# A hybrid transformer block: gated linear, sparse, memory and expert layers

A Trainium2 kernel in raw Bass, and a series of changes to it. Each change is traced through the code, then its result is given.

The sync engine streams weight tiles through a `ring` of four slots. The scalar engine makes a leading part of each half tile in `WH`, the vector engine puts the remainder in `WL`, and the tensor engine multiplies both; `split` and `used` count these units. Each output chunk `c` accumulates in one of two pairs of `ps` banks, chosen by `c % 2`, and its reader raises `pair_free[c % 2]` so that the chunk two later may write there. The chunks serve in turn the gated linear layer, the feed-forward layer, sparse attention, memory attention and the expert queries. At the end the pool engine gathers table rows into eight slots of `rows` by the indices in `STG`, and the vector engine consumes them in order, counting each in `rows_used`.

## The inputs

The reference program's inputs, by name, type and shape:

~~~text
x: float32 [1, 256, 2048]
norm_g: float32 [1, 2, 2048]
gla_w_in: float32 [1, 2048, 6160]
gla_w_a2: float32 [1, 16, 1024]
gla_b_a: float32 [1, 1024]
gla_g_norm: float32 [1, 512]
gla_w_out: float32 [1, 2048, 2048]
pool_w: float32 [0, 4, 512, 512]
pool_scale: float32 [0, 2048]
diff_w_in: float32 [0, 2048, 6144]
diff_q_gain: float32 [0, 128]
diff_k_gain: float32 [0, 128]
diff_lambda: float32 [0, 4, 128]
diff_sub_gain: float32 [0, 256]
diff_w_out: float32 [0, 2048, 2048]
rel_bias: float32 [32, 16]
ffn_w_gu: float32 [1, 2048, 11264]
ffn_w_down: float32 [1, 5632, 2048]
mem_2: float32 [1, 256, 2048]
t5_table_2: float32 [32, 8]
norm_mix_2: float32 [1, 2048]
w_in_2: float32 [1, 2048, 5656]
cmp_pos_k_2: float32 [1, 32, 128]
cmp_w1_k_2: float32 [1, 4096, 128]
cmp_w2_k_2: float32 [1, 128, 128]
cmp_pos_v_2: float32 [1, 32, 128]
cmp_w1_v_2: float32 [1, 4096, 128]
cmp_w2_v_2: float32 [1, 128, 128]
w_out_2: float32 [1, 2048, 2048]
norm_mem_q_2: float32 [1, 2048]
norm_mem_kv_2: float32 [1, 2048]
w_mem_q_2: float32 [1, 2048, 512]
w_mem_k_2: float32 [1, 2048, 512]
w_mem_v_2: float32 [1, 2048, 512]
w_mem_o_2: float32 [1, 512, 2048]
norm_ffn_2: float32 [1, 2048]
peer_w_q_2: float32 [1, 2048, 2048]
peer_sub_keys_2: float32 [1, 8, 2, 128, 128]
peer_u_2: float32 [1, 16384, 2048]
peer_v_2: float32 [1, 16384, 2048]
norm_final_2: float32 [2048]
~~~

## The kernel

This version passes the check below. Parts that the changes do not touch are left out, as marked.

~~~python
import math
from contextlib import ExitStack
import numpy as np
import concourse.bass as bass
from concourse import mybir
P = 128
D = 2048
KD = D // P
TOK = 256
TT = TOK // P
GLA_H, GLA_DK, GLA_DV, GLA_RANK = 4, D // 2, D, 16
FFN = ((8 * D + 3 * 256 - 1) // (3 * 256)) * 256
NSA_H, NSA_G, SB_H, DH = 8, 2, 8, 128
NSA_R = NSA_H // NSA_G
CMP_LEN, CMP_STRIDE = 32, 16
N_CMP = (TOK - CMP_LEN) // CMP_STRIDE + 1
BUCKETS, MAX_DIST = 32, 128
MEM_H, N_MEM = 4, 256
PEER_H, PEER_K, PEER_KEYS = 8, 16, 128
PEER_E = PEER_H * PEER_K
NEG = -1e30
EPS = 1e-6
ATT_SCALE = DH ** -0.5
GLA_SCALE = (GLA_DK // GLA_H) ** -0.5
LEVELS = [64, 32, 16, 8, 4, 2, 1]
SB_START, SB_END = 16512, 229368
CH = 512
TILE = 2048
RING = 4
UNIT = TILE // 2
UNITS = 4
ROWS = 8
T_GLA_IN = 0
T_GLA_OUT = T_GLA_IN + 48
T_GU = T_GLA_OUT + 16
N_GU = 2 * FFN // CH
T_DOWN = T_GU + 4 * N_GU
N_DOWN = FFN // P
T_IN2 = T_DOWN + N_DOWN
T_CMP = T_IN2 + 44
T_OUT2 = T_CMP + 4
T_MEM = T_OUT2 + 16
T_MEMO = T_MEM + 12
T_PQ = T_MEMO + 4
N_TILES = T_PQ + 16
C_ID, C_ONE = 0, 128
C_AFTER = 256
C_SB = C_AFTER + 128
C_CV = C_SB + 384
C_I16 = C_CV + 32
N_KEPT = C_I16 + 16
C_DIAG = N_KEPT
C_LVL = C_DIAG + 128
C_OH = C_LVL + 128 * len(LEVELS)
N_CONST = C_OH + 512
W_G0, W_G1, W_GMIX, W_GMQ, W_GMKV, W_GFFN = 0, 16, 32, 48, 64, 80
W_BA, W_GN = 96, 104
W_GATE = 112
W_POS = W_GATE + 384
W_W2 = W_POS + 64
W_TAB = W_W2 + 256
W_KEPT = W_TAB + 8
W_ALR = W_KEPT
W_A2 = W_ALR + 256
N_PAR = W_A2 + 1024
def shape_constants():
    c = np.zeros((P, N_CONST), np.float32)
    i = np.arange(P)
    s, t = i[:, None], i[None, :]
    c[:, C_ID:C_ID + P] = np.eye(P)
    c[:, C_ONE:C_ONE + P] = 1
# ... lines 72 to 88 left out
    c[:, C_I16:C_I16 + 16] = np.arange(16)
    return c
def gelu(ch, V, ALU, dve, sem, x, tmp, poly, tanh):
    ch.link(V.tensor_tensor(tmp, x, x, ALU.mult))
    ch.link(V.tensor_scalar(tmp, tmp, 0.044715, 1.0, ALU.mult, ALU.add))
    ch.mark(V.tensor_tensor(tmp, tmp, x, ALU.mult), poly)
    dve.wait_ge(sem(tanh), 1)
# ... lines 96 to 100 left out
        ch.post(V.max_index(i[:, 0:8], v[:, 0:8], s))
        ch.post(V.match_replace(s2, v[:, 0:8], s, -3.0e38))
    ch.join()
    for s, s2, v, i in rows:
        ch.post(V.max(v[:, 8:16], s2))
    ch.join()
    for s, s2, v, i in rows:
        ch.post(V.max_index(i[:, 8:16], v[:, 8:16], s2))
    ch.join()
def hybrid_block(nc, stream, par, consts, xT, memT, subk, gfin_row, u_tab, v_tab, bias_scratch, bias_rows, out):
    f32, u32 = mybir.dt.float32, mybir.dt.uint32
    ALU = mybir.AluOpType
    ACT = mybir.ActivationFunctionType
    X = mybir.AxisListType.X
    with ExitStack() as ctx:
        def sb(name, shape, dt=f32):
            return ctx.enter_context(nc.sbuf_tensor(name, shape, dt))
        sems = {}
        def sem(name):
            if name not in sems:
                sems[name] = ctx.enter_context(nc.semaphore(name))
            return sems[name]
        f32r = mybir.dt.float32r
        at = SB_START
        def place(name, shape, dt=f32, at=at):
            return nc.alloc_sbuf_tensor_at(name, shape, dt, offset=at), at + 4 * int(np.prod(shape[1:]))
        rows, _ = place("rows", [P, ROWS, D])
        ring, at = place("ring", [P, RING, TILE], at=at)
        WH, at = place("WH", [P, UNITS, UNIT], f32r, at)
        WL, at = place("WL", [P, UNITS, UNIT], f32r, at)
        XT, at = place("XT", [P, KD, TOK], at=at)
        XR, _ = place("XR", [P, TT, D], at=at)
# ... lines 133 to 137 left out
        ps = ctx.enter_context(nc.psum_tensor("ps", [P, 8, 512], f32))
        N_ARENA = (SB_END - at) // 4
        ARENA_AT = at
        arena, _ = place("arena", [P, N_ARENA], at=at)
        def split_views(name, at, tiles):
            h, b = place(name + "_h", [P, tiles, TOK], f32r, ARENA_AT + 4 * at)
            l, b = place(name + "_l", [P, tiles, TOK], f32r, b)
            return h, l, (b - ARENA_AT) // 4
        def take(at, *shape, parts=P):
            n = int(np.prod(shape))
            assert at + n <= N_ARENA, (at, n)
            v = arena[0:parts, at:at + n]
            names = "abcd"[:len(shape)]
            if len(shape) > 1:
                v = v.rearrange(f"p ({' '.join(names)}) -> p {' '.join(names)}",
                                **{k: s for k, s in zip(names[1:], shape[1:])})
            return v, at + n
        ident, ones = CO[:, C_ID:C_ID + P], CO[:, C_ONE:C_ONE + P]
        QK, a = take(0, 16, TOK)
# ... lines 157 to 160 left out
        RS = XT
        SC, a = take(a, GLA_H, 3, P)
        TMP, a = take(a, 8, P)
        AT, _ = take(a - 8 * P, TOK, parts=GLA_RANK)
        GC, a = take(a, N_CONST - N_KEPT)
        GP, a = take(a, N_PAR - W_KEPT)
        QP, KP = QPK[:, 0:8, :], QPK[:, 8:16, :]
# ... lines 168 to 181 left out
        BIAS = [BIAS0, BIAS1]
        BLK, _ = take(a, 2, CMP_LEN, 2 * N_CMP)
# ... lines 184 to 192 left out
        PTCS = [PTC0, PTC1]
# ... lines 194 to 199 left out
        MNH, MNL, _ = split_views("MN", a, KD)
# ... lines 201 to 228 left out
        XN = XR
        JUNK = S2.rearrange("p a b -> p (a b)")
        GROW = SS.rearrange("p a b -> p (a b)")
        FIN = HN
# ... lines 233 to 237 left out
        TI, BI, BH, IDU, STG = (v.bitcast(u32) for v in (TI, BI, BH, IDU, STG))
# ... lines 239 to 244 left out
        NORMS = {
# ... lines 246 to 249 left out
        ACT_SQUARES = {"norm0": [0, 1], "norm1": [0, 1, 2], "norm2": [2, 0, 1], "memn": [0, 1], "norm3": [0, 1, 2], "norm4": [0, 1, 2]}
        DVE_SQUARES = {"norm0": [2, 3], "norm1": [3], "norm2": [3], "memn": [2, 3], "norm3": [3], "norm4": [3]}
        def wait_norm(eng, step, name):
            eng.wait_ge(sem(step + "_ready"), NORMS[step].index(name) + 1)
        def wait_square(eng, name, g):
            for side, groups in (("act", ACT_SQUARES), ("dve", DVE_SQUARES)):
                if g in groups[name]:
                    before = sum(len(groups[m]) for m in NORMS["sums"][:NORMS["sums"].index(name)])
                    eng.wait_ge(sem(f"squares_{side}"), before + groups[name].index(g) + 1)
        def norm_group(name, g):
            return 4 * NORMS["sums"].index(name) + g + 1
        class Chain:
            def __init__(self, eng, name):
                self.eng, self.sem, self.n, self.off = eng, sem(name), 0, 0
            def post(self, ins):
                self.n += 1
                ins.then_inc(self.sem, 1)
            def join(self):
                self.eng.wait_ge(self.sem, self.off + self.n)
            def link(self, ins):
                self.post(ins)
                self.join()
            def mark(self, ins, name):
                self.link(ins)
                self.eng.sem_inc(sem(name), 1)
        def half_tile(t, at):
            return t[:, at % UNITS, :]
        def raw_half(u):
            return ring[:, u // 2 % RING, (u % 2) * UNIT:(u % 2 + 1) * UNIT]
        def split_hi(act, u, i=0):
            if u % 2 == 0:
                act.wait_ge(full[u // 2 % RING], 16 * (u // 2 // RING + 1) + i * 32)
            if u >= UNITS:
                act.wait_ge(used, i * 16 + (u - UNITS + 1))
                act.wait_ge(sem("params_in"), 32)
            nc.scalar.activation(half_tile(WH, u), raw_half(u), ACT.Copy).then_inc(hi_done, 1)
        def split_lo(dve, u, i=0):
            dve.wait_ge(hi_done, i * 16 + (u + 1))
            dve.wait_ge(sem("params_in"), 32)
            nc.vector.tensor_tensor(half_tile(WL, u), raw_half(u), half_tile(WH, u).bitcast(f32), ALU.subtract).then_inc(split, 1)
        class Splitter:
            def __init__(self, eng, step):
                self.eng, self.step, self.next = eng, step, 0
            def until(self, tiles):
                while self.next < min(2 * tiles + UNITS, 2 * n_all):
                    self.step(self.eng, self.next)
                    self.next += 1
        n_all = N_TILES
        chunk_of = {}
        n = 0
        for name, count in (("gla", 12), ("gla_out", 4), ("gu", N_GU), ("in2", 11), ("out2", 4),
                            ("mem", 3), ("memo", 4), ("pq", 4)):
            chunk_of[name] = n
            n += count
        def pair(c):
            return ps[:, 2 * (c % 2):2 * (c % 2) + 2, :]
        def pair_sub(c):
            return pair(c).rearrange("p b (s t) -> p (b s) t", t=TOK)
        block = ctx.enter_context(nc.Block())
        @block.sync
        def _(sp):
            sp.dma_start(XT[:, :, :], xT).then_inc(sem("x_in"), 16)
            sp.dma_start(CO[:, :], consts[:, 0:N_KEPT]).then_inc(sem("consts_in"), 16)
            sp.dma_start(GC, consts[:, N_KEPT:N_CONST]).then_inc(sem("consts_in"), 16)
            sp.dma_start(PA[:, :], par[:, 0:W_KEPT]).then_inc(sem("params_in"), 16)
            sp.dma_start(GP, par[:, W_KEPT:N_PAR]).then_inc(sem("params_in"), 16)
            for s in range(RING):
                sp.dma_start(ring[:, s, :], stream[s]).then_inc(full[s], 16)
            with sp.Fori(1, n_all // RING) as i:
                for s in range(RING):
                    sp.wait_ge(split, i * (2 * RING) + 2 * (s + 1 - RING))
                    sp.dma_start(ring[:, s, :], stream[bass.ds(i * RING + s, 1)].rearrange("a p n -> (a p) n")).then_inc(full[s], 16)
            sp.wait_ge(sem("final_ready"), 1)
            sp.dma_start(out, FIN[:, :, :]).then_inc(sem("out_written"), 16)
            sp.wait_ge(sem("out_written"), 16)
        @block.tensor
        def _(pe):
            mm = nc.tensor.matmul
            def three(o, pairs, start, stop):
                for n, (l, r) in enumerate(pairs):
                    last = mm(o, l, r, start=start and n == 0, stop=stop and n == 2)
                return last
            def chunk(c, t, rhs, form, tiles=4, i=0, i_pair=0, ready=None):
                xh, xl = rhs
                if c >= 2 or not isinstance(i, int):
                    pe.wait_ge(pair_free[c % 2], c // 2 + i_pair)
                for u in range(2 * t, 2 * (t + tiles)):
                    if ready and u % 2 == 0:
                        name, count = ready
                        pe.wait_ge(sem(name), count + (u // 2 - t))
                    pe.wait_ge(split, i * 16 + (u + 1))
                    wh, wl = (half_tile(w, u).rearrange("p (k n) -> p k n", k=2) for w in (WH, WL))
                    for k in range(2):
                        kt = 2 * (u - 2 * t) + k
                        first, end = kt == 0, kt == 4 * tiles - 1
                        if form == "T":
                            o = pair_sub(c)
                            for s in range(4):
                                h, l = wh[:, k, s * P:(s + 1) * P], wl[:, k, s * P:(s + 1) * P]
                                last = three(o[:, s, :], ((h, xh[:, kt, :]), (h, xl[:, kt, :]), (l, xh[:, kt, :])),
                                             start=first and s % 2 == 0, stop=end and s % 2 == 1)
                        else:
                            o = pair(c)
                            for s in range(TT):
                                h, l = xh[:, kt, s * P:(s + 1) * P], xl[:, kt, s * P:(s + 1) * P]
                                last = three(o[:, s, :], ((h, wh[:, k, :]), (h, wl[:, k, :]), (l, wh[:, k, :])),
                                             start=first, stop=end)
                    last.then_inc(used, 1)
            def chunks(c, t, count, rhs, form, ready):
                with pe.Fori(0, count // 2) as i:
                    for j in range(2):
                        chunk(c + j, t + 4 * j, rhs, form, i=i, i_pair=i, ready=ready)
            def square_sum(name, src, groups, bank=4):
                order = (ACT_SQUARES[name] + DVE_SQUARES[name])
                for g in groups:
                    wait_square(pe, name, g)
                    for k in range(4):
                        last = mm(ps[:, bank, 0:TOK], ones, src[:, 4 * g + k, :], start=g == order[0] and k == 0,
                                  stop=g == order[3] and k == 3)
                if groups[-1] == order[3]:
                    last.then_inc(sem("sums_ready"), 1)
            XX = (HH, HL)
# ... lines 372 to 429 left out
                              start=j == 0, stop=j == 3)
            last.then_inc(sem("gla_o_summed"), 1)
            for n in range(4):
                chunk(chunk_of["gla_out"] + n, T_GLA_OUT + 4 * n, XX, "T", ready=("gla_y_split", 1))
                if n:
                    square_sum("norm1", SQ1, [n - 1])
            square_sum("norm1", SQ1, [3])
            chunks(chunk_of["gu"], T_GU, N_GU, XX, "T", ("norm_split", norm_group("norm1", 0)))
            c = chunk_of["in2"]
            pe.wait_ge(pair_free[0], c // 2)
            pe.wait_ge(pair_free[1], c // 2)
            pe.wait_ge(sem("ffn_act_ready"), N_GU)
            allo = ps[:, :, :].rearrange("p b (s t) -> p (b s) t", t=TOK)
            def down(j, i=0, first=False, end=False):
                if j % 4 == 0:
                    pe.wait_ge(sem("ffn_act_split"), i * 2 + (j // 4 + 1))
                for u in range(2 * (T_DOWN + j), 2 * (T_DOWN + j) + 2):
                    pe.wait_ge(split, i * 16 + (u + 1))
                    for m in range(8):
                        s = 8 * (u % 2) + m
                        h, l = half_tile(WH, u)[:, m * P:(m + 1) * P], half_tile(WL, u)[:, m * P:(m + 1) * P]
                        xh, xl = HH[:, j % 8, :], HL[:, j % 8, :]
                        last = three(allo[:, s, :], ((h, xh), (h, xl), (l, xh)),
                                     start=first and s % 2 == 0, stop=end and s % 2 == 1)
                    last.then_inc(used, 1)
            for j in range(8):
# ... lines 456 to 459 left out
            for j in range(N_DOWN // 8 * 8, N_DOWN):
                down(j, end=j == N_DOWN - 1)
            square_sum("norm2", SQ2, [2, 0, 1, 3])
            for n, form in enumerate("TTTTNTTTTNN"):
                chunk(c + n, T_IN2 + 4 * n, XX, form, ready=("norm_split", norm_group("norm2", 0)))
            for tt in range(TT):
                for k in range(KD):
# ... lines 467 to 484 left out
            last.then_inc(sem("cmp_out"), 1)
            pe.wait_ge(sem("cmp_out_read"), 1)
            pe.wait_ge(sem("gates_ready"), 1)
            for tt in range(TT):
                for h in range(NSA_H):
                    g = h // NSA_R
                    last = mm(ps[:, 4 + tt, h * 16:h * 16 + N_CMP], QN[:, h, tt * P:(tt + 1) * P],
                              GE[:, 1, g * N_CMP:(g + 1) * N_CMP], start=True, stop=True)
                last.then_inc(sem("cmp_logits"), 1)
            pe.wait_ge(pair_free[0], (c + 11 + 1) // 2)
            pe.wait_ge(pair_free[1], (c + 11) // 2)
            def nsa_logits(n):
                g, b, tt = n // 4, n // 2 % 2, n % 2
                keys = (tt + 1) * P
                if n >= 2:
                    pe.wait_ge(sem("nsa_logits_read"), n - 1)
                elif n == 1:
                    pe.wait_ge(sem("cmp_logits_read"), 2)
                for r in range(NSA_R):
                    o = ps[:, 2 + 2 * (n % 2) + r // 2, (r % 2) * TOK:(r % 2) * TOK + keys]
                    last = mm(o, QN[:, NSA_R * g + r, tt * P:(tt + 1) * P], KSW[:, 2 * b + g, 0:keys],
                              start=True, stop=True)
                last.then_inc(sem("nsa_logits"), 1)
            def nsa_transposes(n):
                tt = n % 2
                pe.wait_ge(sem("nsa_p"), n + 1)
                pe.wait_ge(sem("transposes_read"), n + 4)
                for st in range(tt + 1):
                    for r in range(NSA_R):
                        last = nc.tensor.transpose(ps[:, 6 + st, r * P:(r + 1) * P], L[:, n % 2, r, st * P:(st + 1) * P], ident)
                last.then_inc(sem("transposes"), 1)
            def cmp_transposes(g, tt):
                n = 2 * g + tt
                pe.wait_ge(sem("cmp_p"), tt + 1)
                if n >= 2:
                    pe.wait_ge(sem("transposes_read"), n - 1)
                for r in range(NSA_R):
                    last = nc.tensor.transpose(ps[0:N_CMP, 6 + n % 2, r * P:(r + 1) * P], PC[:, tt, NSA_R * g + r, :], ident)
                last.then_inc(sem("transposes"), 1)
# ... lines 524 to 574 left out
            for n in range(4):
                chunk(c + n, T_OUT2 + 4 * n, XX, "T")
                if n == 0:
                    square_sum("memn", SQ3, [0, 1, 2, 3])
                if n >= 2:
                    square_sum("norm3", SQ3, [n - 2], bank=5)
            c = chunk_of["mem"]
            chunk(c, T_MEM, (MNH, MNL), "T", ready=("norm_split", norm_group("memn", 0)))
            square_sum("norm3", SQ3, [2, 3], bank=5)
            chunk(c + 1, T_MEM + 4, (MNH, MNL), "N")
            chunk(c + 2, T_MEM + 8, XX, "T", ready=("norm_split", norm_group("norm3", 0)))
            pe.wait_ge(sem("mem_qk_ready"), 2)
            pe.wait_ge(sem("mem_v_ready"), 1)
            for tt in range(TT):
                for h in range(MEM_H):
                    last = mm(ps[:, 4 + 2 * tt + h // 2, (h % 2) * N_MEM:(h % 2 + 1) * N_MEM],
                              MQ[:, h, tt * P:(tt + 1) * P], MK[:, h, :], start=True, stop=True)
                last.then_inc(sem("mem_logits"), 1)
            pe.wait_ge(pair_free[0], (c + 3 + 1) // 2)
            pe.wait_ge(pair_free[1], (c + 3) // 2)
            for tt in range(TT):
                pe.wait_ge(sem("mem_p"), tt + 1)
                for st in range(2):
                    for h in range(MEM_H):
                        last = nc.tensor.transpose(ps[:, 2 * tt + st, h * P:(h + 1) * P], ME[:, tt, h, st * P:(st + 1) * P], ident)
                last.then_inc(sem("mem_transposes"), 1)
            pe.wait_ge(sem("mem_pt"), 2)
            for h in range(MEM_H):
                o = ps[:, 4 + h // 2, (h % 2) * TOK:(h % 2 + 1) * TOK]
# ... lines 604 to 611 left out
            c = chunk_of["pq"]
            chunks(c, T_PQ, 4, XX, "T", ("norm_split", norm_group("norm4", 0)))
            pe.wait_ge(sem("pq_ready"), 4)
            pe.wait_ge(sem("subkeys_in"), 16)
            def turn(src, n0):
                for m in range(8):
                    n = n0 + m
                    tt, k0 = m // 4, 4 * (m % 4)
                    if n >= 4:
                        pe.wait_ge(sem("turned_read"), n - 3)
                    for k in range(4):
                        last = nc.tensor.transpose(ps[:, n % 4, k * P:(k + 1) * P], src[:, k0 + k, tt * P:(tt + 1) * P], ident)
                    last.then_inc(sem("turned"), 1)
# ... lines 625 to 633 left out
        def _(pool):
            ch = Chain(pool, "pool_chain")
            pool.wait_ge(sem("bias_row"), 1)
            ch.mark(nc.gpsimd.affine_select(out=rstd[0:NSA_H, 2:4, :], in_=rstd[0:NSA_H, 2:4, :], pattern=[[-1, 512]],
                                            compare_op=ALU.is_ge, fill=NEG, base=255, channel_multiplier=0), "bias_row_masked")
            pool.wait_ge(sem("bias_row_masked"), 1)
            pool.dma_start(bias_scratch, rstd[0:NSA_H, 2:4, :].rearrange("h a b -> h (a b)")).then_inc(sem("bias_stored"), 16)
            pool.wait_ge(sem("bias_stored"), 16)
            row = bass.AP(bias_scratch.tensor, 0, [[0, P], [512, NSA_H], [1, 512]])
            pool.dma_start(bias_rows, row).then_inc(sem("bias_repeated"), 16)
            pool.wait_ge(sem("alr_ready"), 1)
            pool.wait_ge(sem("norm_split"), 4)
            ch.link(nc.gpsimd.memset(KP, 0.0))
            pool.wait_ge(sem("decayed_cleared"), 1)
            for n in range(1, 9):
                pool.wait_ge(sem("level_exp"), n)
                if n >= 2:
                    pool.wait_ge(sem("level_scores"), n)
                if n == 1:
                    ins = nc.gpsimd.tensor_tensor(KP[:, :, 0:P], QK[:, 8:16, 0:P],
# ... lines 654 to 659 left out
                ch.mark(ins, "level_factors_ready_k")
            pool.wait_ge(sem("down_added"), 4)
            pool.wait_ge(sem("bias_repeated"), 16)
            for tt in range(TT):
                toe = bass.AP(bias_rows.tensor, 255 - tt * P, [[NSA_H * 512 - 1, P], [512, NSA_H], [1, (tt + 1) * P]])
                pool.dma_start(BIAS[tt], toe).then_inc(sem("bias_in"), 16)
            pool.wait_ge(sem("nsa_o"), 2)
            pool.dma_start(ML[:, :, :], memT).then_inc(sem("mem_in"), 16)
            pool.wait_ge(sem("memo_done"), 1)
            pool.dma_start(SK[:, :, :], subk).then_inc(sem("subkeys_in"), 16)
            last_row = pool.to_reg(PEER_KEYS * PEER_KEYS - 1)
            pool.wait_ge(used, 2 * N_TILES)
            for tab, table in enumerate((u_tab, v_tab)):
                per = PEER_E // 16
                for tt in range(TT):
                    base = (tab * TT + tt) * per
                    if tab == 0:
                        pool.wait_ge(sem("experts_ready"), tt + 1)
                    elif tt == 0:
                        pool.dma_start(GROW, bass.AP(gfin_row.tensor, 0, [[0, P], [1, D]])).then_inc(sem("gfin_in"), 16)
                    with pool.Fori(0, per) as i:
                        for half in range(2):
                            pool.wait_ge(sem("rows_used"), i * 16 + (16 * base + 8 * half))
                            pool.wait_ge(sem("consts_in"), 32)
                            nc.gpsimd.tensor_copy(STG[:, half, :], IDU[:, bass.ds(i * 16 + (tt * PEER_E + 8 * half), 8)]).then_inc(sem("index_copied"), 1)
                            pool.wait_ge(sem("index_copied"), i * 2 + (2 * base + half + 1))
                            pool.wait_ge(sem("consts_in"), 32)
                            for s in range(8):
                                pool.wait_ge(sem("rows_used"), i * 16 + (16 * base + 8 * half + s - 7 + 8))
                                pool.sem_inc(sem("slots_given"), 1)
                                nc.gpsimd.indirect_dma_start(
                                    out=rows[:, s, :], out_offset=None, in_=table,
                                    in_offset=bass.IndirectOffsetOnAxis(ap=STG[:, half, s:s + 1], axis=0),
                                    bounds_check=last_row, oob_is_err=False).then_inc(sem(f"row_in{s}"), 16)
        @block.scalar
        def _(act):
            ch = Chain(act, "act_chain")
            A = nc.scalar.activation
            W = Splitter(act, split_hi)
            def squares(name, src, dst, groups=None):
                for g in ACT_SQUARES[name] if groups is None else groups:
                    A(dst[:, 4 * g:4 * g + 4, :], src[:, 4 * g:4 * g + 4, :], ACT.Square).then_inc(sem("squares_act"), 1)
            def root(name, cols):
                wait_norm(act, "means", name)
                ch.mark(A(cols, cols, ACT.Sqrt), "roots_ready")
            def leading(name, src, dst):
                for g in range(4):
                    act.wait_ge(sem("norm_scaled"), 4 * norm_group(name, g))
                    A(dst[:, 4 * g:4 * g + 4, :], src[:, 4 * g:4 * g + 4, :], ACT.Copy).then_inc(sem("norm_leading"), 1)
            act.wait_ge(sem("x_in"), 16)
            squares("norm0", XT, SQ0)
            root("norm0", rstd[:, 0, :])
            W.until(0)
            leading("norm0", SQ0, HH)
            for n in range(4):
                W.until(4 * n + 4)
                act.wait_ge(used, 8 * n + 8)
                ch.link(A(QK[:, 4 * n:4 * n + 4, :], pair_sub(n), ACT.Copy))
                act.sem_inc(pair_free[n % 2], 1)
                act.sem_inc(sem("qk_ready"), 1)
            act.wait_ge(sem("alr_ready"), 1)
# ... lines 721 to 726 left out
            def gla_chunk(n):
                c = 4 + n
                W.until(4 * c + 4)
                act.wait_ge(used, 8 * c + 8)
                if n < 4:
                    ch.link(A(VN[:, :, n * CH:(n + 1) * CH], pair(c), ACT.Copy))
                    act.sem_inc(pair_free[c % 2], 1)
                    act.sem_inc(sem("v_ready"), 1)
                else:
                    m = n - 4
                    ch.mark(A(RS[:, 4 * m:4 * m + 4, :], pair_sub(c), ACT.Tanh, scale=0.5), "r_tanh")
            def level_exp(n):
                act.wait_ge(sem("level_diff"), n)
                ch.mark(A(flat, flat, ACT.Exp), "level_exp")
# ... lines 741 to 751 left out
            for h in range(GLA_H):
                act.wait_ge(sem("gla_y"), h + 1)
                A(HH[:, 4 * h:4 * h + 4, :], QPK[:, 4 * h:4 * h + 4, :], ACT.Copy).then_inc(sem("gla_y_leading"), 1)
            act.dma_start(XT[:, :, :], xT).then_inc(sem("x_in"), 16)
            for n in range(4):
                W.until(T_GLA_OUT + 4 * n + 4)
# ... lines 758 to 763 left out
            with act.Fori(0, N_GU // 2) as i:
                for j in range(2):
                    for u in range(2 * (T_GU + 4 * j) + UNITS, 2 * (T_GU + 4 * j + 4) + UNITS):
                        split_hi(act, u, i)
                    act.wait_ge(used, i * 16 + 2 * (T_GU + 4 * j + 4))
                    act.wait_ge(sem("gu_half"), i * 2 + (j + 1))
                    act.wait_ge(sem("params_in"), 32)
# ... lines 771 to 787 left out
            for n, form in enumerate("TTTTNTTTTNN"):
                W.until(T_IN2 + 4 * n + 4)
                act.wait_ge(used, 2 * (T_IN2 + 4 * n + 4))
                ch.link(A(dst[n], pair_sub(c + n) if form == "T" else pair(c + n), ACT.Copy))
                act.sem_inc(pair_free[(c + n) % 2], 1)
# ... lines 793 to 812 left out
            def nsa_exp(n):
                tt = n % 2
                keys = (tt + 1) * P
                act.wait_ge(sem("nsa_max"), n + 1)
                for r in range(NSA_R):
                    ch.post(A(L[:, n % 2, r, 0:keys], L[:, n % 2, r, 0:keys], ACT.Exp, bias=SM[:, 8 * (n % 2) + r:8 * (n % 2) + r + 1],
                              accum_out=SM[:, 16 + 8 * (n % 2) + r:16 + 8 * (n % 2) + r + 1]))
                ch.join()
                act.sem_inc(sem("nsa_exp"), 1)
            def nsa_pt(n):
                g, b, tt = n // 4, n // 2 % 2, n % 2
                act.wait_ge(sem("transposes"), 4 + n + 1)
                if n == 4:
                    act.wait_ge(sem("nsa_o"), 1)
                ch.post(A(PT[:, b, 0:1024].rearrange("p (r t) -> p r t", t=TOK)[:, :, tt * P:(tt + 1) * P],
                          ps[:, 6, :].rearrange("p (r t) -> p r t", t=P), ACT.Copy))
                if tt:
                    ch.post(A(PT[:, b, 1024:1536], ps[:, 7, :], ACT.Copy))
                ch.join()
                act.sem_inc(sem("transposes_read"), 1)
            def nsa_o(g):
                act.wait_ge(sem("nsa_o"), g + 1)
                A(HH[:, 4 * g:4 * g + 4, :], ps[:, 0:2, :].rearrange("p b (s t) -> p (b s) t", t=TOK), ACT.Copy).then_inc(sem("attention_leading"), 1)
# ... lines 836 to 866 left out
            for n, (d, form, name) in enumerate(((MK, "T", "mem_qk_ready"), (MV, "N", "mem_v_ready"), (MQ, "T", "mem_qk_ready"))):
                W.until(T_MEM + 4 * n + 4)
                act.wait_ge(used, 2 * (T_MEM + 4 * n + 4))
                ch.mark(A(d, pair_sub(c + n) if form == "T" else pair(c + n), ACT.Copy), name)
                act.sem_inc(pair_free[(c + n) % 2], 1)
# ... lines 872 to 898 left out
            for n in range(4):
                W.until(T_PQ + 4 * n + 4)
                act.wait_ge(used, 2 * (T_PQ + 4 * n + 4))
                ch.mark(A(PQ[:, 4 * n:4 * n + 4, :], pair_sub(c + n), ACT.Copy), "pq_ready")
                act.sem_inc(pair_free[(c + n) % 2], 1)
# ... lines 904 to 919 left out
        def _(dve):
            ch = Chain(dve, "dve_chain")
            V = nc.vector
            W = Splitter(dve, split_lo)
            def squares(name, src, dst):
                for g in DVE_SQUARES[name]:
                    v = src[:, 4 * g:4 * g + 4, :]
                    V.tensor_tensor(dst[:, 4 * g:4 * g + 4, :], v, v, ALU.mult).then_inc(sem("squares_dve"), 1)
            def rest(whole, lead, low, counter):
                V.tensor_tensor(low, whole, lead.bitcast(f32), ALU.subtract).then_inc(sem(counter), 1)
# ... lines 930 to 944 left out
            def add_chunk(c, t, n, per, name):
                W.until(t + per * (n + 1))
                dve.wait_ge(used, 2 * (t + per * (n + 1)))
                x = XT[:, 4 * n:4 * n + 4, :]
                ch.mark(V.tensor_tensor(x, x, pair_sub(c + n), ALU.add), name)
                dve.sem_inc(pair_free[(c + n) % 2], 1)
# ... lines 951 to 989 left out
            def level_q(n):
                dve.wait_ge(sem("level_exp"), n)
                if n >= 2:
                    dve.wait_ge(sem("level_scores"), n)
                if n == 1:
                    ins = V.tensor_tensor(QP[:, :, P:TOK], QK[:, 0:8, P:TOK], E[:, 0, :].rearrange("p (a b) -> p a b", b=P), ALU.mult)
                else:
                    m = LEVELS[n - 2]
                    qp = QP.rearrange("p a (b two m) -> p (a b) two m", two=2, m=m)[:, :, 1, :]
                    qq = QK[:, 0:8, :].rearrange("p a (b two m) -> p (a b) two m", two=2, m=m)[:, :, 1, :]
                    ins = V.tensor_tensor(qp, qq, E[:, 0, :].rearrange("p (a m) -> p a m", m=m), ALU.mult)
                ch.mark(ins, "level_factors_ready_q")
# ... lines 1002 to 1019 left out
            def r_chunk(m):
                c = 8 + m
                dve.wait_ge(sem("r_tanh"), m + 1)
                r = RS[:, 4 * m:4 * m + 4, :]
                ch.link(V.scalar_tensor_tensor(out=r.rearrange("p (a s) t -> p a (s t)", a=2), in0=r.rearrange("p (a s) t -> p a (s t)", a=2),
                                               scalar=1.0, in1=pair(c), op0=ALU.add, op1=ALU.mult))
                dve.sem_inc(pair_free[c % 2], 1)
# ... lines 1027 to 1081 left out
            def act_batch(b, i=0):
# ... lines 1083 to 1089 left out
                s = slice(4 * (b % 2), 4 * (b % 2) + 4)
                V.tensor_scalar(HH[:, s, :], src, 1.0, None, ALU.mult).then_inc(sem("ffn_act_leading"), 1)
                dve.wait_ge(sem("ffn_act_leading"), i * 2 + (b + 1))
                dve.wait_ge(sem("params_in"), 32)
# ... lines 1094 to 1105 left out
            W.until(T_IN2)
            dve.wait_ge(used, 2 * T_IN2)
            for n in ACT_SQUARES["norm2"] + DVE_SQUARES["norm2"]:
                x = XT[:, 4 * n:4 * n + 4, :]
# ... lines 1110 to 1163 left out
            def front(n):
                g, b, tt = n // 4, n // 2 % 2, n % 2
                keys = (tt + 1) * P
                dve.wait_ge(sem("nsa_logits"), n + 1)
                if n >= 2:
                    dve.wait_ge(sem("transposes"), 4 + n - 1)
                l = L[:, n % 2, :, 0:keys]
                o = ps[:, 2 + 2 * (n % 2):4 + 2 * (n % 2), :].rearrange("p b (s t) -> p (b s) t", t=TOK)[:, :, 0:keys]
                ch.mark(V.scalar_tensor_tensor(out=l, in0=o, scalar=ATT_SCALE, in1=BIAS[tt][:, NSA_R * g:NSA_R * (g + 1), 0:keys],
                                               op0=ALU.mult, op1=ALU.add), "nsa_logits_read")
                ch.mark(V.tensor_reduce(SM[:, 8 * (n % 2):8 * (n % 2) + 4], l, X, ALU.max, negate=True), "nsa_max")
# ... lines 1175 to 1187 left out
            def nsa_o(g):
                dve.wait_ge(sem("attention_leading"), g + 1)
                s = slice(4 * g, 4 * g + 4)
                rest(ps[:, 0:2, :].rearrange("p b (s t) -> p (b s) t", t=TOK), HH[:, s, :], HL[:, s, :], "nsa_o_read")
            def sb_o(n):
                dve.wait_ge(sem("attention_leading"), 2 + n + 1)
                s = slice(8 + 2 * n, 10 + 2 * n)
                rest(ps[:, 4, :].rearrange("p (s t) -> p s t", t=TOK), HH[:, s, :], HL[:, s, :], "sb_o_read")
# ... lines 1196 to 1255 left out
            for tt in range(TT):
# ... lines 1257 to 1273 left out
                bi = BI[:, :, :].rearrange("p h k -> p (h k)")
                ch.post(V.tensor_scalar(BH[:, 0, :], bi, 4, None, ALU.logical_shift_right))
                ch.post(V.tensor_scalar(BH[:, 1, :], bi, 15, None, ALU.bitwise_and))
                ch.join()
                ch.link(V.tensor_copy(BF, BH[:, :, :]))
                i16 = CO[:, C_I16:C_I16 + 16]
                tif = TIF.rearrange("p (h two) k -> p h two k", two=2)
                for half in range(2):
                    for h in range(PEER_H):
                        ch.post(V.tensor_tensor(EQ[:, h, :, :], BF[:, half, 16 * h:16 * h + 16].rearrange("p (k a) -> p k a", a=1).to_broadcast([P, 16, 16]),
                                                i16.rearrange("p (a k) -> p a k", a=1).to_broadcast([P, 16, 16]), ALU.is_equal))
                    ch.join()
                    for h in range(PEER_H):
                        ch.post(V.tensor_tensor(EQ[:, h, :, :], EQ[:, h, :, :],
                                                tif[:, h, half, :].rearrange("p (a k) -> p a k", a=1).to_broadcast([P, 16, 16]), ALU.mult))
                    ch.join()
                    ch.link(V.tensor_reduce(XS[:, half, :], EQ.rearrange("p h k i -> p (h k) i"), X, ALU.add))
                ch.link(V.scalar_tensor_tensor(out=ID[:, tt, :], in0=XS[:, 0, :], scalar=float(PEER_KEYS), in1=XS[:, 1, :],
                                               op0=ALU.mult, op1=ALU.add))
                ch.mark(V.tensor_copy(IDU[:, tt * PEER_E:(tt + 1) * PEER_E], ID[:, tt, :]), "experts_ready")
                dve.wait_ge(sem("gate_exp"), tt + 1)
                s8 = SM8[:, tt, :]
                ch.link(V.tensor_reduce(s8, ga, X, ALU.add))
                ch.link(V.reciprocal(s8, s8))
                ch.link(V.tensor_tensor(ga, ga, s8.rearrange("p (h a) -> p h a", a=1).to_broadcast([P, PEER_H, 16]), ALU.mult))
            dve.wait_ge(sem("turned_read"), 16)
            dve.sem_inc(sem("rows_used"), 8)
            per = PEER_E // 16
            for tt in range(TT):
                base = tt * per
                with dve.Fori(0, per) as i:
                    for s in range(16):
                        dve.wait_ge(sem(f"row_in{s % 8}"), i * 32 + (32 * base + 16 * (s // 8) + 16))
                        dve.wait_ge(sem("rows_used"), i * 16 + (16 * base + s + 8))
                        dve.wait_ge(sem("params_in"), 32)
                        V.tensor_tensor_reduce(out=JUNK, in0=rows[:, s % 8, :], in1=HN[:, tt, :], scale=1.0, scalar=0.0,
                                               op0=ALU.mult, op1=ALU.add, accum_out=ACC[:, s:s + 1]).then_inc(sem("rows_used"), 1)
                    dve.wait_ge(sem("rows_used"), i * 16 + (16 * base + 16 + 8))
                    dve.wait_ge(sem("params_in"), 32)
                    V.tensor_scalar(HI[:, tt, bass.ds(i * 16, 16)], ACC, 1.0, None, ALU.mult).then_inc(sem("dots_kept"), 1)
                    dve.wait_ge(sem("dots_kept"), i + (base + 1))
                    dve.wait_ge(sem("params_in"), 32)
            hi, ga = HI.rearrange("p a b -> p (a b)"), GA.rearrange("p a b -> p (a b)")
            po = EQ.rearrange("p a b c -> p (a b c)")[:, 0:TT * PEER_E]
            gelu(ch, V, ALU, dve, sem, hi, po, "peer_poly", "peer_tanh")
            ch.link(V.scalar_tensor_tensor(out=hi, in0=po, scalar=1.0, in1=hi, op0=ALU.add, op1=ALU.mult))
            ch.link(V.scalar_tensor_tensor(out=hi, in0=hi, scalar=0.5, in1=ga, op0=ALU.mult, op1=ALU.mult))
            for tt in range(TT):
                base = (TT + tt) * per
                with dve.Fori(0, per) as i:
                    for s in range(16):
                        dve.wait_ge(sem(f"row_in{s % 8}"), i * 32 + (32 * base + 16 * (s // 8) + 16))
                        dve.wait_ge(sem("rows_used"), i * 16 + (16 * base + s + 8))
                        dve.wait_ge(sem("params_in"), 32)
                        V.scalar_tensor_tensor(out=XN[:, tt, :], in0=rows[:, s % 8, :], scalar=HI[:, tt, bass.ds(i * 16 + s, 1)],
                                               in1=XN[:, tt, :], op0=ALU.mult, op1=ALU.add).then_inc(sem("rows_used"), 1)
            dve.wait_ge(sem("rows_used"), 8 + 2 * TT * PEER_E)
            dve.sem_inc(sem("sum_ready"), 1)
            dve.wait_ge(sem("final_squares"), 1)
            fs = FS[:, 0, 0:2]
            ch.mark(V.tensor_scalar(fs, fs, 1.0 / D, EPS, ALU.mult, ALU.add), "means_ready")
            wait_norm(dve, "roots", "final")
            ch.link(V.reciprocal(fs, fs))
            dve.wait_ge(sem("gfin_in"), 16)
            for tt in range(TT):
                ch.post(V.scalar_tensor_tensor(out=FIN[:, tt, :], in0=XN[:, tt, :], scalar=fs[:, tt:tt + 1], in1=GROW,
# ... lines 1340 to 1342 left out
def weight_stream(w):
    def tiles(m):
        k, n = m.shape
        kk = 4
        return m.reshape(k // (kk * P), kk, P, n // CH, CH).transpose(3, 0, 2, 1, 4).reshape(-1, P, TILE)
    gla = w["gla_w_in"][0][:, :2 * GLA_DK + 2 * GLA_DV]
    gu = w["ffn_w_gu"][0].reshape(D, 2, FFN // 256, 256).transpose(0, 2, 1, 3).reshape(D, 2 * FFN)
# ... lines 1350 to 1352 left out
    cmp = [w[n][0].reshape(2, 16, P, P).transpose(0, 2, 1, 3).reshape(2, P, TILE) for n in ("cmp_w1_k_2", "cmp_w1_v_2")]
    return np.concatenate([
        tiles(gla), tiles(w["gla_w_out"][0]), tiles(gu), w["ffn_w_down"][0].reshape(N_DOWN, P, TILE), tiles(in2), *cmp,
        tiles(w["w_out_2"][0]), tiles(w["w_mem_k_2"][0]), tiles(w["w_mem_v_2"][0]), tiles(w["w_mem_q_2"][0]),
        tiles(w["w_mem_o_2"][0]), tiles(w["peer_w_q_2"][0])])
def small_parameters(w):
# ... lines 1359 to 1370 left out
    p[:BUCKETS, W_TAB:W_TAB + 8] = w["t5_table_2"]
    return p
def turned(x):
    return np.ascontiguousarray(x.T.reshape(KD, P, -1).transpose(1, 0, 2))
def kernel(**inputs):
# ... lines 1376 to 1392 left out
    args = [nc.dram_tensor(k, a.shape, dt, kind="ExternalInput").ap() for k, a in arrays.items()]
    args.append(nc.dram_tensor("bias_scratch", (NSA_H, 512), dt, kind="Internal").ap())
    args.append(nc.dram_tensor("bias_rows", (P, NSA_H, 512), dt, kind="Internal").ap())
    args.append(nc.dram_tensor("out", (P, TT, D), dt, kind="ExternalOutput").ap())
# ... lines 1397 to 1401 left out
~~~

## The check

Each version is built for the chip and then run in the instruction-level simulator with its race detector on. The run must end, and the outputs must be finite and agree with the reference within bounds. A version can fail by a data race (a PSUM bank conflict among them), a semaphore race, a deadlock, NaN or inf, wrong values, a read of memory that it has not written, or a refusal by the build. The simulator fills memory that was never written with NaN and refuses most reads of bytes that still belong to an earlier tile.

## Change 1, to the kernel above

This one passes the check and is taken as given; a later change starts from it.

~~~diff
--- before.py
+++ after.py
@@ -30,6 +30,7 @@
 UNIT = TILE // 2
 UNITS = 4
 ROWS = 8
+FREE = ROWS + 1
 T_GLA_IN = 0
 T_GLA_OUT = T_GLA_IN + 48
 T_GU = T_GLA_OUT + 16
@@ -331,8 +332,7 @@
                 return last
             def chunk(c, t, rhs, form, tiles=4, i=0, i_pair=0, ready=None):
                 xh, xl = rhs
-                if c >= 2 or not isinstance(i, int):
-                    pe.wait_ge(pair_free[c % 2], c // 2 + i_pair)
+                pe.wait_ge(pair_free[c % 2], c // 2 + 1 + i_pair)
                 for u in range(2 * t, 2 * (t + tiles)):
                     if ready and u % 2 == 0:
                         name, count = ready
@@ -590,8 +590,8 @@
                     last = mm(ps[:, 4 + 2 * tt + h // 2, (h % 2) * N_MEM:(h % 2 + 1) * N_MEM],
                               MQ[:, h, tt * P:(tt + 1) * P], MK[:, h, :], start=True, stop=True)
                 last.then_inc(sem("mem_logits"), 1)
-            pe.wait_ge(pair_free[0], (c + 3 + 1) // 2)
-            pe.wait_ge(pair_free[1], (c + 3) // 2)
+            pe.wait_ge(pair_free[0], (c + 3 + 1) // 2 + 1)
+            pe.wait_ge(pair_free[1], (c + 3) // 2 + 1)
             for tt in range(TT):
                 pe.wait_ge(sem("mem_p"), tt + 1)
                 for st in range(2):
@@ -679,13 +679,13 @@
                         pool.dma_start(GROW, bass.AP(gfin_row.tensor, 0, [[0, P], [1, D]])).then_inc(sem("gfin_in"), 16)
                     with pool.Fori(0, per) as i:
                         for half in range(2):
-                            pool.wait_ge(sem("rows_used"), i * 16 + (16 * base + 8 * half))
+                            pool.wait_ge(sem("rows_used"), i * 16 + (16 * base + 8 * half - 8 + FREE))
                             pool.wait_ge(sem("consts_in"), 32)
                             nc.gpsimd.tensor_copy(STG[:, half, :], IDU[:, bass.ds(i * 16 + (tt * PEER_E + 8 * half), 8)]).then_inc(sem("index_copied"), 1)
                             pool.wait_ge(sem("index_copied"), i * 2 + (2 * base + half + 1))
                             pool.wait_ge(sem("consts_in"), 32)
                             for s in range(8):
-                                pool.wait_ge(sem("rows_used"), i * 16 + (16 * base + 8 * half + s - 7 + 8))
+                                pool.wait_ge(sem("rows_used"), i * 16 + (16 * base + 8 * half + s - 7 + FREE))
                                 pool.sem_inc(sem("slots_given"), 1)
                                 nc.gpsimd.indirect_dma_start(
                                     out=rows[:, s, :], out_offset=None, in_=table,
@@ -706,6 +706,8 @@
                 for g in range(4):
                     act.wait_ge(sem("norm_scaled"), 4 * norm_group(name, g))
                     A(dst[:, 4 * g:4 * g + 4, :], src[:, 4 * g:4 * g + 4, :], ACT.Copy).then_inc(sem("norm_leading"), 1)
+            act.sem_inc(pair_free[0], 1)
+            act.sem_inc(pair_free[1], 1)
             act.wait_ge(sem("x_in"), 16)
             squares("norm0", XT, SQ0)
             root("norm0", rstd[:, 0, :])
@@ -1297,18 +1299,18 @@
                 ch.link(V.reciprocal(s8, s8))
                 ch.link(V.tensor_tensor(ga, ga, s8.rearrange("p (h a) -> p h a", a=1).to_broadcast([P, PEER_H, 16]), ALU.mult))
             dve.wait_ge(sem("turned_read"), 16)
-            dve.sem_inc(sem("rows_used"), 8)
+            dve.sem_inc(sem("rows_used"), FREE)
             per = PEER_E // 16
             for tt in range(TT):
                 base = tt * per
                 with dve.Fori(0, per) as i:
                     for s in range(16):
                         dve.wait_ge(sem(f"row_in{s % 8}"), i * 32 + (32 * base + 16 * (s // 8) + 16))
-                        dve.wait_ge(sem("rows_used"), i * 16 + (16 * base + s + 8))
+                        dve.wait_ge(sem("rows_used"), i * 16 + (16 * base + s + FREE))
                         dve.wait_ge(sem("params_in"), 32)
                         V.tensor_tensor_reduce(out=JUNK, in0=rows[:, s % 8, :], in1=HN[:, tt, :], scale=1.0, scalar=0.0,
                                                op0=ALU.mult, op1=ALU.add, accum_out=ACC[:, s:s + 1]).then_inc(sem("rows_used"), 1)
-                    dve.wait_ge(sem("rows_used"), i * 16 + (16 * base + 16 + 8))
+                    dve.wait_ge(sem("rows_used"), i * 16 + (16 * base + 16 + FREE))
                     dve.wait_ge(sem("params_in"), 32)
                     V.tensor_scalar(HI[:, tt, bass.ds(i * 16, 16)], ACC, 1.0, None, ALU.mult).then_inc(sem("dots_kept"), 1)
                     dve.wait_ge(sem("dots_kept"), i + (base + 1))
@@ -1323,11 +1325,11 @@
                 with dve.Fori(0, per) as i:
                     for s in range(16):
                         dve.wait_ge(sem(f"row_in{s % 8}"), i * 32 + (32 * base + 16 * (s // 8) + 16))
-                        dve.wait_ge(sem("rows_used"), i * 16 + (16 * base + s + 8))
+                        dve.wait_ge(sem("rows_used"), i * 16 + (16 * base + s + FREE))
                         dve.wait_ge(sem("params_in"), 32)
                         V.scalar_tensor_tensor(out=XN[:, tt, :], in0=rows[:, s % 8, :], scalar=HI[:, tt, bass.ds(i * 16 + s, 1)],
                                                in1=XN[:, tt, :], op0=ALU.mult, op1=ALU.add).then_inc(sem("rows_used"), 1)
-            dve.wait_ge(sem("rows_used"), 8 + 2 * TT * PEER_E)
+            dve.wait_ge(sem("rows_used"), FREE + 2 * TT * PEER_E)
             dve.sem_inc(sem("sum_ready"), 1)
             dve.wait_ge(sem("final_squares"), 1)
             fs = FS[:, 0, 0:2]
~~~

## Change 2, on top of change 1

~~~diff
--- before.py
+++ after.py
@@ -436,8 +436,8 @@
             square_sum("norm1", SQ1, [3])
             chunks(chunk_of["gu"], T_GU, N_GU, XX, "T", ("norm_split", norm_group("norm1", 0)))
             c = chunk_of["in2"]
-            pe.wait_ge(pair_free[0], c // 2)
-            pe.wait_ge(pair_free[1], c // 2)
+            pe.wait_ge(pair_free[0], c // 2 + 1)
+            pe.wait_ge(pair_free[1], c // 2 + 1)
             pe.wait_ge(sem("ffn_act_ready"), N_GU)
             allo = ps[:, :, :].rearrange("p b (s t) -> p (b s) t", t=TOK)
             def down(j, i=0, first=False, end=False):
@@ -491,8 +491,8 @@
                     last = mm(ps[:, 4 + tt, h * 16:h * 16 + N_CMP], QN[:, h, tt * P:(tt + 1) * P],
                               GE[:, 1, g * N_CMP:(g + 1) * N_CMP], start=True, stop=True)
                 last.then_inc(sem("cmp_logits"), 1)
-            pe.wait_ge(pair_free[0], (c + 11 + 1) // 2)
-            pe.wait_ge(pair_free[1], (c + 11) // 2)
+            pe.wait_ge(pair_free[0], (c + 11 + 1) // 2 + 1)
+            pe.wait_ge(pair_free[1], (c + 11) // 2 + 1)
             def nsa_logits(n):
                 g, b, tt = n // 4, n // 2 % 2, n % 2
                 keys = (tt + 1) * P
~~~

The change adds one to the `pair_free` waits that precede `down` and `nsa_logits`, in a version where each `pair_free` semaphore starts with one credit. Two things are to be checked: whether the releases issued before each of these waits can reach the raised counts, and whether every `pair_free` wait now implies that the last chunk in its `ps` banks has been read.

`chunk_of` counts 12 `gla`, 4 `gla_out` and 22 `gu` chunks ahead of `in2`, so `c` is 38 and each parity has had 19 chunks before `down`. With one release per chunk and one credit the count is 20, and `c // 2 + 1` is 20. After eleven more chunks there are 25 even and 24 odd ones, which gives 26 and 25; the two expressions before `nsa_logits` evaluate to exactly these. Without the credit they ask for 19, 25 and 24 releases, as the kernel above does. The `in2` readers wait for `used` at 480 at most, which chunks already issued supply, so the counts are reached.

A wait for k + 1 now means k releases. `chunk` asks for `c // 2 + 1 + i_pair`, and `c // 2 + i_pair` chunks of that parity precede it. None is issued before its predecessor's release, so the first k releases belong to the first k chunks. Thus 20 covers chunks 36 and 37, 26 and 25 cover 48 and 47, and 29 before the memory transposes covers 54 and 55.

Verdict: it passes the check.

Result: the version passed the check.

## Change 3, on top of change 2

~~~diff
--- before.py
+++ after.py
@@ -590,8 +590,8 @@
                     last = mm(ps[:, 4 + 2 * tt + h // 2, (h % 2) * N_MEM:(h % 2 + 1) * N_MEM],
                               MQ[:, h, tt * P:(tt + 1) * P], MK[:, h, :], start=True, stop=True)
                 last.then_inc(sem("mem_logits"), 1)
-            pe.wait_ge(pair_free[0], (c + 3 + 1) // 2 + 1)
-            pe.wait_ge(pair_free[1], (c + 3) // 2 + 1)
+            pe.wait_ge(pair_free[0], (c + 3 + 1) // 2)
+            pe.wait_ge(pair_free[1], (c + 3) // 2)
             for tt in range(TT):
                 pe.wait_ge(sem("mem_p"), tt + 1)
                 for st in range(2):
@@ -679,7 +679,7 @@
                         pool.dma_start(GROW, bass.AP(gfin_row.tensor, 0, [[0, P], [1, D]])).then_inc(sem("gfin_in"), 16)
                     with pool.Fori(0, per) as i:
                         for half in range(2):
-                            pool.wait_ge(sem("rows_used"), i * 16 + (16 * base + 8 * half - 8 + FREE))
+                            pool.wait_ge(sem("rows_used"), i * 16 + (16 * base + 8 * half))
                             pool.wait_ge(sem("consts_in"), 32)
                             nc.gpsimd.tensor_copy(STG[:, half, :], IDU[:, bass.ds(i * 16 + (tt * PEER_E + 8 * half), 8)]).then_inc(sem("index_copied"), 1)
                             pool.wait_ge(sem("index_copied"), i * 2 + (2 * base + half + 1))
~~~

The change lowers by one the two `pair_free` waits before the memory transposes and the pool's `rows_used` wait before the `STG` copy, while the initial credits stay. Two things are to be checked: whether the `mem` chunks in `ps` banks 0 to 3 have been read before the transposes write there, and whether all gathers using an `STG` half have finished before it is overwritten.

The transposes write `ps[:, 2 * tt + st, ...]`, banks 0 to 3. With `c` at 53 both waits are now 28, met by the credit and 27 releases, so they cover chunks only up to 52 and 53. Chunks 54, in banks 0 and 1, and 55, in banks 2 and 3, are covered elsewhere: before the memory logits the tensor engine waits for `mem_qk_ready` at 2 and `mem_v_ready` at 1. The scalar engine raises these through `ch.mark`, which joins each copy out of `ps` first, and the three marks are chunks 53, 54 and 55. The banks have been read.

Number the blocks of eight gathers b. Block b refills the half last used by block b - 2, whose rows end at 8b - 9. The new wait is 8b; as `rows_used` starts at 9, it proves rows up to 8b - 10. However, the pool has already waited, for the last gather of block b - 1, until 8b + 1, which proves row 8b - 9. A row is counted after its `row_in` wait, so its gather has ended. Blocks 0 and 1 have no earlier block to wait for, their waits are again the 0 and 8 of the kernel above, and `experts_ready` covers `IDU`.

Verdict: it passes the check.

Result: the version passed the check.

## Change 4, on top of change 2

~~~diff
--- before.py
+++ after.py
@@ -1310,7 +1310,7 @@
                         dve.wait_ge(sem("params_in"), 32)
                         V.tensor_tensor_reduce(out=JUNK, in0=rows[:, s % 8, :], in1=HN[:, tt, :], scale=1.0, scalar=0.0,
                                                op0=ALU.mult, op1=ALU.add, accum_out=ACC[:, s:s + 1]).then_inc(sem("rows_used"), 1)
-                    dve.wait_ge(sem("rows_used"), i * 16 + (16 * base + 16 + FREE))
+                    dve.wait_ge(sem("rows_used"), i * 16 + (16 * base + 16 + 8))
                     dve.wait_ge(sem("params_in"), 32)
                     V.tensor_scalar(HI[:, tt, bass.ds(i * 16, 16)], ACC, 1.0, None, ALU.mult).then_inc(sem("dots_kept"), 1)
                     dve.wait_ge(sem("dots_kept"), i + (base + 1))
~~~

The change lowers by one the vector engine's `rows_used` wait before the copy of `ACC` into `HI`, replacing `FREE` with 8. Two things are to be checked: whether all sixteen `tensor_tensor_reduce` results in `ACC` are complete when the `tensor_scalar` reads them, and whether the `dots_kept` wait still keeps the next iteration from overwriting `ACC` before that read ends.

`rows_used` starts at `FREE`, 9, and each `tensor_tensor_reduce` adds one when it completes. In the first trip, with `base` and `i` both 0, the sixteenth one, `s` 15, is issued after the wait for 0 + 15 + 9 = 24, when fifteen are complete. The changed wait is for 16 + 8 = 24, the same count, so it passes at once and says nothing about `s` 15, whose completion makes the count 25. The wait on `params_in` was met long before. `V.tensor_scalar` then reads all sixteen columns of `ACC`, while `ACC[:, 15:16]` is still the `accum_out` of an unfinished instruction. Both run on the vector engine, but the Trainium skill's VectorE page states that its drain does not make such a read safe: a per-partition statistic used as the next instruction's scalar operand comes back stale, and so does the tail of a tile just written. This is a race on column 15.

The `dots_kept` side holds. `V.tensor_scalar` adds one per trip, and the wait for `i + (base + 1)` counts the current trip's copy, so the next trip's first write to `ACC` follows that read. The fault is therefore the read of `ACC`, in every trip.

Verdict: it fails with a data race.

Result: the version failed with a data race.

~~~text
RaceCondition: Single-core race (core 0)
READ(arena_60) without proper synchronization with prior op WRITE(arena_60) which is DVE instruction #1433, but this READ is only synchronized with DVE instructions through #1432.
Prior Instruction I-14287 : DVE TENSOR_TENSOR_REDUCE wait:S[params_in]>=32 out=[dt.float32@arena_60_set+12288:[[21878, 128], [1, 2048]], dt.float32@arena_60_set+20383:[[21878, 128], [1, 1]]] in=[dt.float32@rows_49_set+14336:[[16384, 128], [1, 2048]], dt.float32@arena_60_set+6144:[[21878, 128], [1, 2048]], 0, 1] isa_opcode=174 verify=True op_name=TENSOR_TENSOR_REDUCE rd1_en=True subdim=0 shape=CustomDveShape.TTSS imm2=0.0 row=1 perf_max=0 stateful=False 
[cut]
~~~

## Change 5, to the kernel above

~~~diff
--- before.py
+++ after.py
@@ -590,8 +590,8 @@
                     last = mm(ps[:, 4 + 2 * tt + h // 2, (h % 2) * N_MEM:(h % 2 + 1) * N_MEM],
                               MQ[:, h, tt * P:(tt + 1) * P], MK[:, h, :], start=True, stop=True)
                 last.then_inc(sem("mem_logits"), 1)
-            pe.wait_ge(pair_free[0], (c + 3 + 1) // 2)
-            pe.wait_ge(pair_free[1], (c + 3) // 2)
+            pe.wait_ge(pair_free[0], (c + 3 + 1) // 2 + 1)
+            pe.wait_ge(pair_free[1], (c + 3) // 2 + 1)
             for tt in range(TT):
                 pe.wait_ge(sem("mem_p"), tt + 1)
                 for st in range(2):
~~~

The change raises by one the two `pair_free` waits that the tensor engine makes between the memory logits and the memory transposes. Two things are to be checked: whether the releases that can occur before this point bring `pair_free[0]` and `pair_free[1]` to the counts awaited, and whether `ps` banks 0 to 3 have been read before the transposes of `ME` write them.

`c` is 53 here, so `(c + 3 + 1) // 2 + 1` and `(c + 3) // 2 + 1` are both 29. Each chunk is released once by its reader, and no credit is given in this kernel. The chunks issued so far are 0 to 55, which is 28 even and 28 odd ones, so both semaphores stop at 28. The 29th release of `pair_free[0]` must come from chunk 56, the first of `memo`, or from a later even chunk.

The tensor engine issues all of those after this wait. Their readers first wait for `used`: at least 2 * (T_MEMO + 1) = 546 for `memo`, and 2 * (T_PQ + 4) = 560 for the scalar engine's first `pq` copy. Only matmuls raise `used`, and it stands at 544. The transposes behind the wait never run either, so `mem_transposes` stays 0 and no work on them can begin. The tensor engine waits for a release, and every release waits for the tensor engine.

Banks 0 to 3 had in fact been read: `mem_qk_ready` at 2 and `mem_v_ready` at 1 cover chunks 53 to 55. The circle stops the program all the same.

Verdict: it deadlocks.

Result: the version deadlocked.

~~~text
DeadlockException: Deadlock detected!
simulate(): machine quiescent with 8 timeline(s) still parked — deadlock:
  Core 0: PE waits for ACT, ACT waits for PE.
  The program has branches, so an instruction said to be still to come may never run.
  Core 0: PE is stuck at I-8209 (EventSemaphore, just before kernel.py:599): chunk_pair0_read (Sem107) is 28 and must be >= 29. ACT I-11408 (EventSemaphore, just before kernel.py:285) would add 1, but comes 51 instructions after I-11319, where ACT is stuck; 3 more instructions would add to it.
  Core 0: ACT is stuck at I-11319 (Activation, kernel.py:886): mem_transposes (Sem165) is 0 and must be >= 1. PE I-8217 (Matmult, kernel.py:599) would add 1, but comes 8 instructions after I-8209, where PE is stuck; 1 more instruction would add to it.
[cut]
~~~
